# Hybrid layer: state-space scan, sigmoid attention, gated mixing, output projection, layer norm

A Trainium2 kernel in Tile, and a series of changes to it. Each change is traced through the code, then its result is given.

The kernel projects 512 token columns and 16 meta columns, held as a high part `Xh` and a low part `Xl`, against weight chunks that `load_upto` fetches and `prep_upto` splits in the same way. `mm3` adds three products per pair into PSUM accumulators from `acc_p`, and each unit's `finish` function evacuates them when the next `slot` begins. Every slot of the projection units issues eight pieces of matmuls, and before each piece `run_fillers` issues the scheduled fillers whose offset has come: parameter steps, state-space stages and attention stages. These fillers share tagged buffers such as `X1`, `X2`, `aux` and `aux2`, which hand their slots on in the order of the first writes. The framework adds the semaphores for every dependence between engines, so the order in which stages are emitted is what the code must get right.

## The inputs

The reference program's inputs, by name, type and shape:

~~~text
x: float32 [1, 512, 2048]
meta_tokens: float32 [16, 2048]
w_in: float32 [1, 2048, 6144]
ssm_lambda_re: float32 [1, 64, 64]
ssm_lambda_im: float32 [1, 64, 64]
ssm_log_dt: float32 [1, 64]
ssm_b_re: float32 [1, 64, 64, 16]
ssm_b_im: float32 [1, 64, 64, 16]
ssm_c_re: float32 [1, 64, 16, 64]
ssm_c_im: float32 [1, 64, 16, 64]
ssm_d: float32 [1, 64, 16]
w_glu: float32 [1, 1024, 2048]
b_glu: float32 [1, 2048]
w_branch_ssm: float32 [1, 1024, 2048]
w_branch_sb: float32 [1, 1024, 2048]
w_gate: float32 [1, 2048, 4096]
b_gate: float32 [1, 4096]
w_out: float32 [1, 2048, 2048]
ln_gain: float32 [1, 2048]
ln_bias: float32 [1, 2048]
~~~

## The kernel

This version passes the check below. Parts that the changes do not touch are left out, as marked.

~~~python
from contextlib import ExitStack
import concourse.bass as bass
import concourse.tile as tile
from concourse import mybir
from concourse._compat import with_exitstack
F32 = mybir.dt.float32
F32R = mybir.dt.float32r
BF16 = mybir.dt.bfloat16
I32 = mybir.dt.int32
ACTF = mybir.ActivationFunctionType
ALU = mybir.AluOpType
PSUM = bass.MemoryType.PSUM
DRAM = bass.MemoryType.DRAM
P = 128
D = 2048
KT = D // P
T = 8
NK = 66
MK = 2
L = T * NK
S = 512
SK = S // T
NM = T * MK
HALF = ((0, 256), (256, L))
LP = 576
NT = 8
NG = 8
HOLD = 7
ALPHA = 2.0 ** 0.25
EPS = 1e-5
RMAGIC = 12582912.0
# ... lines 32 to 52 left out
):
    nc = tc.nc
    V, A, PE, SP, G = nc.vector, nc.scalar, nc.tensor, nc.sync, nc.gpsimd
    def pool(name, bufs=1, space=None, side=None):
        kw = dict(name=name, bufs=bufs)
        if space is not None:
            kw["space"] = space
        else:
            kw["reuse_waits"] = "tile"
            if side is not None:
                kw["side"] = side
        st = ExitStack()
        p = st.enter_context(tc.tile_pool(**kw))
        return p, st
    dram = ctx.enter_context(tc.tile_pool(name="dram", bufs=1, space=DRAM))
    acc_p = ctx.enter_context(tc.tile_pool(name="acc", bufs=4, space=PSUM))
    aux_p = ctx.enter_context(tc.tile_pool(name="aux", bufs=2, space=PSUM))
    aux2_p = ctx.enter_context(tc.tile_pool(name="aux2", bufs=1, space=PSUM))
    const = ctx.enter_context(tc.tile_pool(name="const", bufs=1))
    top = ctx.enter_context(tc.tile_pool(name="top", bufs=1, side="right"))
    top.tile([P, 24], F32, name="toppad")
    raw_p = ctx.enter_context(tc.tile_pool(name="raw", bufs=3))
    hi_p = ctx.enter_context(tc.tile_pool(name="hi", bufs=3))
    lo_p = ctx.enter_context(tc.tile_pool(name="lo", bufs=3))
    NCH = wst.shape[0]
    use, at_, br_ = list(range(96)), 112, []
    for kind, _ in MIX_ORDER:
        n_ = 4 if kind == "g" else 2
        (use if kind == "g" else br_).extend(range(at_, at_ + n_))
        at_ += n_
    use += list(range(96, 112)) + br_ + list(range(at_, NCH))
    def tt(out, a, b, op, eng=V):
        eng.tensor_tensor(out, a, b, op)
    def split_lo(lo, src, hi):
        tt(lo, src, hi.bitcast(F32), ALU.subtract)
    def aux(two=False):
        if two:
            return aux2_p.tile([P, 1024], F32, name="aux2")
        return aux_p.tile([P, 512], F32, name="aux")
# ... lines 92 to 95 left out
    def load_upto(c):
        while issued[0] <= min(c, NCH - 1):
            t = raw_p.tile([P, 1024], F32, tag="raw", name="raw")
            SP.dma_start(out=t, in_=wst[use[issued[0]]])
            raws[issued[0]] = t
            issued[0] += 1
    def prep_upto(c):
        while prepped[0] <= min(c, NCH - 1):
# ... lines 104 to 106 left out
            h = hp.tile([P, 1024], F32R, tag="hi", name="whi")
            lo = lp.tile([P, 1024], F32R, tag="lo", name="wlo")
            A.copy(h, t)
            split_lo(lo, t, h)
            his[i], los[i] = h, lo
            prepped[0] += 1
    def mm3(o, ah, al, bh, bl, start, stop):
        PE.matmul(o, ah, bh, start=start, stop=False)
        PE.matmul(o, ah, bl, start=False, stop=False)
        PE.matmul(o, al, bh, start=False, stop=stop)
    jk = lambda ap, n: ap.rearrange("p (j k) -> p j k", k=n)
    nat = lambda ap: ap.rearrange("p (k j) -> p j k", j=T)
    ud = [dram.tile([P, L], F32, name=f"ud{i}") for i in range(NT)]
    zd = [dram.tile([P, S], F32, name=f"zd{i}") for i in range(NT)]
    gd = [dram.tile([P, S], F32, name=f"gd{i}") for i in range(NT)]
    od = [dram.tile([P, S], F32, name=f"od{i}") for i in range(NT)]
    gtd = [dram.tile([P, S], F32, name=f"gtd{i}") for i in range(2 * KT)]
    sd = [dram.tile([16, NG * 240], F32, name=f"sd{i}") for i in range(NT)]
    pvd = [dram.tile([T, 64, 64], F32, name=f"pvd{r}") for r in range(2)]
# ... lines 126 to 129 left out
    def run_fillers():
        while fillers and fillers[0][0] <= piece[0]:
            fillers.pop(0)[1]()
    def schedule(items):
        fillers.extend((piece[0] + p_, f) for p_, f in items)
        fillers.sort(key=lambda t: t[0])
    def slot(pieces, finish=None, chunks=1, ahead=2):
        c = ctr[0]
        prep_upto(c + chunks - 1 + ahead)
        while pend:
            pend.pop(0)()
        h = [his.pop(c + x) for x in range(chunks)]
        lo = [los.pop(c + x) for x in range(chunks)]
        if chunks == 1:
            h, lo = h[0], lo[0]
        for k, f in enumerate(pieces):
            if k == 5 and ahead:
                load_upto(c + chunks - 1 + ahead + 3)
            run_fillers()
            f(h, lo)
            piece[0] += 1
        ctr[0] += chunks
        if finish is not None:
            pend.append(finish)
    with tc.manual_schedule():
        xp, x_st = pool("x", side="left")
        xp.tile([P, 48], F32, name="xpad")
        Xh = xp.tile([P, KT, LP], F32R, name="Xh")
        Xl = xp.tile([P, KT, LP], F32R, name="Xl")
        cp, c_st = pool("ssmc", side="right")
        ma, ma_st = pool("mainA", side="right")
        tp, t_st = pool("tmp", side="right")
        lr = tp.tile([P, P], F32, name="lr")
        li = tp.tile([P, P], F32, name="li")
        dt = tp.tile([P, P], F32, name="dt")
        xts = {}
        def load_x(c, n):
            xt = tp.tile([P, 2, L], F32, tag="xt", bufs=4, name="xt")
            SP.dma_start(out=xt[:, 0:n, :], in_=xT[:, c:c + n, :])
            xts[c] = xt[:, 0:n, :], n
            for e in range(1, n):
                xts[c + e] = xt[:, e:e + 1, :], 0
        def split_x(c):
            x, n = xts[c]
            r = x[:, 0, :].rearrange("p (j k) -> p j k", k=NK)[:, :, MK:NK]
            h, lo = jk(Xh[:, c, 0:S], SK), jk(Xl[:, c, 0:S], SK)
            A.copy(h, r)
            if n:
                m = x.rearrange("p c (j k) -> p c j k", k=NK)[:, :, :, 0:MK]
                mh_, ml_ = (t[:, c:c + n, S:L].rearrange("p c (j k) -> p c j k", k=MK) for t in (Xh, Xl))
                A.copy(mh_, m)
            split_lo(lo, r, h)
            if n:
                split_lo(ml_, m, mh_)
        held[3] = (tp, tp)
        first, last_ = slice(0, 256), slice(256, 1024)
        def load_part(c, cs_):
            if c not in raws:
                raws[c] = raw_p.tile([P, 1024], F32, tag="raw", name="raw")
            SP.dma_start(out=raws[c][:, cs_], in_=wst[c][:, cs_])
        def prep_part(c, cs_):
            if c not in his:
                his[c] = hi_p.tile([P, 1024], F32R, tag="hi", name="whi")
                los[c] = lo_p.tile([P, 1024], F32R, tag="lo", name="wlo")
            A.copy(his[c][:, cs_], raws[c][:, cs_])
            split_lo(los[c][:, cs_], raws[c][:, cs_], his[c][:, cs_])
        load_x(0, 1)
        load_part(0, first)
# ... lines 198 to 202 left out
        load_x(4, 2)
        for t_, src in ((dt, ldt), (lr, lam[0]), (li, lam[1])):
            SP.dma_start(out=t_, in_=src)
        load_x(6, 2)
# ... lines 207 to 213 left out
        ident = const.tile([P, P], F32, name="ident")
        sgn2 = const.tile([P, 2], F32, name="sgn2")
        sgn, nsgn = sgn2[:, 0:1], sgn2[:, 1:2]
        bg = const.tile([P, 16], F32, name="bg")
        bga = const.tile([P, 32], F32, name="bga")
        masku = const.tile([P, P], F32, name="masku")
        maskl = const.tile([P, P], F32, name="maskl")
        def load_const():
            SP.dma_start(out=ident, in_=cid)
            SP.dma_start(out=sgn2, in_=csgn)
            SP.dma_start(out=bg, in_=bglu)
            SP.dma_start(out=bga, in_=bgate)
            SP.dma_start(out=masku, in_=cmask)
        one = const.tile([P, 1], F32, name="one")
        G.memset(one, 1.0)
        nt_ = [0]
        def tmp(e, tag="g"):
            nt_[0] += 1
            return tp.tile([P, P], F32, tag="ds" + tag, bufs=11 if tag == "v" else 6, name=f"ds{nt_[0]}")
        def ts(o, a, s1, s2, op0, op1, e=V):
            e.tensor_scalar(o, a, s1, s2, op0, op1)
        def stt(o, a, s, b, op0, op1, e=V):
            if e is V:
                e.scalar_tensor_tensor(o, a, s, b, op0, op1)
            else:
                t = tp.tile([P, P], F32, tag="sttg", bufs=2, name="sttg")
                e.tensor_single_scalar(t, a, s, op0)
                tt(o, t, b, op1, e)
        def vexp(o, x0, e, tag):
            x = tmp(e, tag)
            ts(x, x0, -200.0, 100.0, ALU.max, ALU.min, e)
            yield
            n = tmp(e, tag)
            ts(n, x, 1.4426950408889634, RMAGIC, ALU.mult, ALU.add, e)
            yield
            ts(n, n, -RMAGIC, 0.0, ALU.add, ALU.add, e)
            yield
            r = tmp(e, tag)
            stt(r, n, -0.693359375, x, ALU.mult, ALU.add, e)
            yield
            stt(r, n, 2.12194440e-4, r, ALU.mult, ALU.add, e)
            yield
            q = tmp(e, tag)
            ts(q, r, 1.0 / 5040, 0.0, ALU.mult, ALU.add, e)
            yield
            for k, c in enumerate((1.0 / 720, 1.0 / 120, 1.0 / 24, 1.0 / 6, 0.5, 1.0)):
                stt(q, q, c, r, ALU.add, ALU.mult, e)
                yield
            n1 = tmp(e, tag)
            ts(n1, n, -126.0, 127.0, ALU.max, ALU.min, e)
            yield
            n2 = tmp(e, tag)
            tt(n2, n, n1, ALU.subtract, e)
            yield
            ts(n2, n2, -126.0, 127.0, ALU.max, ALU.min, e)
            yield
            s1 = tp.tile([P, P], I32, tag="ib", bufs=4, name="s1")
            ts(s1, n1, 127.0, 8388608.0, ALU.add, ALU.mult, e)
            yield
            s2 = tp.tile([P, P], I32, tag="ib", bufs=4, name="s2")
            ts(s2, n2, 127.0, 8388608.0, ALU.add, ALU.mult, e)
            yield
            stt(q, q, 1.0, s1.bitcast(F32), ALU.add, ALU.mult, e)
            yield
            tt(o, q, s2.bitcast(F32), ALU.mult, e)
            yield
        def vsincos(so, co, th, e, tag):
            n = tmp(e, tag)
            ts(n, th, 0.6366197723675814, RMAGIC, ALU.mult, ALU.add, e)
# ... lines 283 to 357 left out
        def cmul(orr, oi, ar, ai, br, bi, shape, e):
# ... lines 359 to 363 left out
            if e not in cmt:
                if e is G:
                    cmt[e] = [hs[:, 256 * (k % 2):256 * (k % 2 + 1)] for k in range(4)]
                else:
                    t = [tp.tile([P, 2, L], F32, tag="xt", bufs=4, name=f"cmv{k}") for k in range(2)]
# ... lines 369 to 379 left out
        def power_table(tr, ti, n, w, e):
            m = 1
            while m < n:
                c = min(m, n - m)
                yield from cmul(
                    tr[:, m + 1:m + 1 + c, :], ti[:, m + 1:m + 1 + c, :],
                    tr[:, 1:1 + c, :], ti[:, 1:1 + c, :],
# ... lines 387 to 391 left out
        mag = tp.tile([P, P], F32, name="mag")
        sn = tp.tile([P, P], F32, name="sn")
        cs = tp.tile([P, P], F32, name="cs")
        th = tp.tile([P, P], F32, name="th")
        be1 = cp.tile([P, T, 64], F32, name="be1")
        be2 = cp.tile([P, T, 64], F32, name="be2")
        frc = cp.tile([P, 64, 2], F32, name="frc")
        fic = cp.tile([P, 64, 2], F32, name="fic")
        mg8 = cp.tile([P, 64], F32, name="mg8")
        ebr = cp.tile([P, T, 64], F32, name="ebr")
        ebi = cp.tile([P, T, 64], F32, name="ebi")
        ear = cp.tile([P, 9, 64], F32, name="ear")
        eai = cp.tile([P, 9, 64], F32, name="eai")
        d0 = cp.tile([P, NG, NK], F32, name="d0")
        ut = cp.tile([P, NG * NK + 64], F32, name="ut")
        hs = cp.tile([P, NG * NK + 64], F32, name="hs")
        zer = tp.tile([16, 112], F32, name="zer")
        def params_a():
            yield from vexp(dt, dt, V, "m")
            tt(mag, lr, dt, ALU.mult)
            tt(th, li, dt, ALU.mult)
            yield
        def params_v():
            gens = [vsincos(sn, cs, th, V, "v"), vexp(mag, mag, V, "m")]
            while gens:
                for g in list(gens):
                    try:
                        next(g)
                    except StopIteration:
                        gens.remove(g)
                yield
        def params_g():
            tt(mg8, mag[:, 0:64], mag[:, 0:64], ALU.mult, G)
            tt(mg8, mg8, mg8, ALU.mult, G)
            tt(mg8, mg8, mg8, ALU.mult, G)
            yield from params_e()
        def params_w():
            pwr = tp.tile([P, T + 1, P], F32, name="pwr")
            pwi = tp.tile([P, T + 1, P], F32, name="pwi")
            V.memset(pwr[:, 0, :], 1.0)
            V.memset(pwi[:, 0, :], 0.0)
            tt(pwr[:, 1, :], mag, cs, ALU.mult)
            tt(pwi[:, 1, :], mag, sn, ALU.mult)
            yield
            den, d2, rden, nr, e1, e2 = (tmp(V, "m") for _ in range(6))
            fr = tp.tile([P, P], F32, name="fr")
            fi = tp.tile([P, P], F32, name="fi")
            tt(den, lr, lr, ALU.mult)
            tt(d2, li, li, ALU.mult)
            tt(den, den, d2, ALU.add)
            yield
            V.reciprocal(rden, den)
            ts(nr, pwr[:, 1, :], -1.0, 0.0, ALU.add, ALU.add)
            yield
            tt(fr, nr, lr, ALU.mult)
# ... lines 447 to 465 left out
            pvt = tp.tile([P, 2, L], F32, tag="xt", bufs=4, name="pvt")
# ... lines 467 to 475 left out
        def params_e():
# ... lines 477 to 479 left out
            for step in range(6):
# ... lines 481 to 483 left out
                u1r, u1i = tmp(G)[:, 0:64], tmp(G)[:, 0:64]
                yield from cmul(u1r, u1i, u0r, u0i, u0r, u0i, [P, 64], G)
                u0r, u0i = u1r, u1i
            G.tensor_copy(ear[:, 1, :], u0r)
            G.tensor_copy(eai[:, 1, :], u0i)
            yield from power_table(ebr, ebi, T - 1, 64, G)
            yield from power_table(ear, eai, 8, 64, G)
        def drain(g):
            for _ in g:
                pass
        G.memset(zer, 0.0)
        G.memset(d0, 0.0)
        G.memset(ut[:, NG * NK:], 0.0)
        G.memset(hs[:, NG * NK:], 0.0)
        for t_, v_ in ((ebr, 1.0), (ebi, 0.0), (ear, 1.0), (eai, 0.0)):
            G.memset(t_[:, 0, :], v_)
        def steps(g, at, end, n):
            def one_(g=g):
                next(g, None)
            return [(at + ((end - at) * k) // n, one_) for k in range(n)] + [(end, lambda: drain(g))]
        gv_, gw_ = params_v(), params_w()
        pvt_ = []
        def store_pv():
            for src, dst in pvt_:
                SP.dma_start(out=dst.rearrange("j g p -> g j p"), in_=src)
        schedule(
            [(18, lambda: [SP.dma_start(out=sd[i].rearrange("c (g t) -> c g t", t=240)[:, :, 0:112],
                                            in_=zer[:, None, :].to_broadcast([16, NG, 112]))
                           for i in range(NT)])]
            + steps(params_a(), 3, 10, 22)
            + [(7, lambda: ts(maskl, masku, -1.0, 1.0, ALU.mult, ALU.add, G))]
            + steps(gv_, 10, 26, 52)
            + [(26, lambda: drain(params_g()))]
            + steps(gw_, 27, 54, 37)
            + [(55, store_pv)]
        )
        mp = None
        def open_main():
            nonlocal mp
            t_st.close()
            mp, st = pool("mainB", side="right")
            at = []
            for nm in ("h", "l"):
                at.append(mp.tile([P, 5, 256], F32R, name=f"at{nm}"))
            return st, at
        def tb(nm, shape, dt_=F32, bufs=1):
            return mp.tile(shape, dt_, tag=nm, bufs=bufs, name=nm)
        def ta(nm, shape, dt_=F32, bufs=1):
            return ma.tile(shape, dt_, tag=nm, bufs=bufs, name=nm)
        tiles = [{} for _ in range(NT)]
        def ssm_load(i):
            gs = slice(NG * i, NG * (i + 1))
            W = tiles[i]
            def f1():
                pp = tb("X1", [P, 2, NG, 64])
                W["pr"], W["pi"] = pp[:, 0], pp[:, 1]
                for r in range(2):
                    SP.dma_start(
                        out=pp[:, r].rearrange("p g q -> p (g q)"),
                        in_=bass.AP(pvd[r].tensor, pvd[r].offset + NG * 64 * i, [[4096, T], [0, 16], [1, NG * 64]]),
                    )
            def f2():
                bb_ = tb("X2", [P, 2, NG, 64])
                W["br"], W["bi"] = bb_[:, 0], bb_[:, 1]
                W["dd"] = tb("dd", [32, NG, 16])
                SP.dma_start(out=W["dd"], in_=dsk[:, gs, :])
                SP.dma_start(out=bb_, in_=brep[:, :, gs, :])
                cb = tb("cb", [P, 4, NG, 16])
                SP.dma_start(out=cb, in_=cbst[:, :, gs, :])
                for k, nm in enumerate(("c1", "c2", "b1", "b2")):
                    W[nm] = cb[:, k]
            def f3():
                ec = W["ec"] = tb("ec", [P, NG, 72])
                es = W["es"] = tb("es", [P, NG, 72])
                t1, t2 = tb("tA", [P, NG, 72]), tb("tB", [P, NG, 72])
                sh = [P, NG, 9, 8]
                v4 = lambda t: t.rearrange("p g (a b) -> p g a b", b=8)
                va = lambda t: t[:, :, gs].rearrange("p a g -> p g a")[:, :, :, None].to_broadcast(sh)
                vb = lambda t: t[:, :, gs].rearrange("p b g -> p g b")[:, :, None, :].to_broadcast(sh)
                tt(v4(t1), va(ear), vb(ebr), ALU.mult)
                tt(v4(t2), va(eai), vb(ebi), ALU.mult)
                tt(ec, t1, t2, ALU.subtract)
                t3, t4 = tb("tA", [P, NG, 72]), tb("tB", [P, NG, 72])
                tt(v4(t3), va(ear), vb(ebi), ALU.mult)
                tt(v4(t4), va(eai), vb(ebr), ALU.mult)
                tt(es, t3, t4, ALU.add)
            return f1, f2, f3
        def ssm_stages(i):
            gs = slice(NG * i, NG * (i + 1))
            W = tiles[i]
            def s0():
                SP.dma_start(
                    out=ut[:, 0:NG * NK],
                    in_=bass.AP(ud[i].tensor, ud[i].offset, [[NK, T], [L, P], [1, NK]]),
                )
            def s1():
                vt = W["vt"] = tb("vt", [P, NG, 2, 64])
                t1, t2 = tb("tA", [P, NG, 64]), tb("tB", [P, NG, 64])
# ... lines 582 to 587 left out
                tt(vt[:, :, 1, :], t3, t4, ALU.add)
            def s1b():
                bb = W["bb"] = tb("bb", [P, NG, 2, 16])
                t5 = tb("tA", [P, NG, 2, 16])
# ... lines 592 to 596 left out
                tt(dd, dd, ident[0:32, None, 0:16].to_broadcast([32, NG, 16]), ALU.mult)
            def s2(k):
                def f():
                    if k == 0:
                        W["ot"] = tb("ot", [P, NG, T, 16])
                        W["o2"] = tb("X1", [P, NG, T, 16])
                    if k < 2:
                        o, c, b = ((W["ot"], "c1", be1), (W["o2"], "c2", be2))[k]
                        tt(
                            o,
                            W[c][:, :, None, :].to_broadcast([P, NG, T, 16]),
                            b[:, :, gs].rearrange("p t g -> p g t")[:, :, :, None].to_broadcast([P, NG, T, 16]),
                            ALU.mult,
                        )
                    else:
                        tt(W["ot"], W["ot"], W["o2"], ALU.add)
                return f
            def s3():
                r = aux(True)
                rv = r[0:32, 0:512].rearrange("p (g t) -> p g t", t=64)
# ... lines 617 to 622 left out
                W["rv"] = rv
            def s3b():
                rv = W["rv"]
                sev = tb("X1", [32, NG, 64])
# ... lines 627 to 631 left out
                )
            def s4():
                W["mt"] = tb("X2", [P, NG, P])
                SP.dma_start(
# ... lines 636 to 656 left out
            def s5b():
                w1, w2 = W["w"]
                tt(w1, w1, w2, ALU.add)
                zz = W["zz"] = tb("zz", [P, NG, NK])
                fl = lambda t: t.rearrange("p g k -> p (g k)")
                V.tensor_tensor_scan(fl(zz), fl(d0), fl(w1), 0.0, ALU.mult, ALU.add)
# ... lines 663 to 671 left out
            def s7():
                yp = aux(True).rearrange("p (g t) -> p g t", t=P)
                for g in range(NG):
                    PE.matmul(
                        yp[:, g, 0:SK], W["ot"][:, g].rearrange("p t c -> p (t c)"),
                        hs[:, g * NK + MK - 1:g * NK + MK - 1 + SK], start=True, stop=False,
                    )
                    PE.matmul(
                        yp[:, g, 0:SK], W["mt"][:, g, :],
                        ut[:, g * NK + MK:g * NK + MK + SK], start=False, stop=True,
                    )
                W["yp"] = yp
            def s7b():
                y = W["y"] = tb("zz", [P, NG, SK])
                A.copy(y, W["yp"][:, :, 0:SK])
            def s8():
                y = W["y"]
                t1 = tb("tA", [P, NG, SK])
                tt(t1, y, y, ALU.mult)
                V.tensor_scalar(t1, t1, 0.044715, 1.0, ALU.mult, ALU.add)
                tt(t1, t1, y, ALU.mult)
                sg = W["sg"] = tb("tB", [P, NG, SK])
                A.activation(sg, t1, ACTF.Sigmoid, scale=1.5957691216057308)
            def s9():
                z = tb("tA", [P, NG, SK])
                tt(z, W["y"], W["sg"], ALU.mult)
                A.dma_start(
                    out=bass.AP(zd[i].tensor, zd[i].offset, [[SK, T], [S, P], [1, SK]]),
                    in_=z.rearrange("p g k -> p (g k)"),
                )
            a = [(13, s1), (16, s1b), (20, s2(0)), (24, s2(1)), (26, s2(2)), (38, s3), (40, s3b), (46, s4)]
            if i == 0:
                a = [(24, s1), (27, s1b), (29, s2(0)), (31, s2(1)), (33, s2(2)), (44, s3), (46, s3b), (52, s4)]
            return [(0, s0)] + a + [
                (50, s5), (52, s5a), (55, s5b), (57, s5c), (66, s7), (69, s7b), (71, s8), (74, s9)]
        SCALE = 1.0 / float(P) ** 0.5
        NKEY = [16 + 128 * (b + 1) for b in range(4)]
        KOFF = [0, 144, 416, 816]
        heads = {}
        def att_stages(h):
            hd = heads[h]
            W = {}
            ev = []
            def evac(dst, src):
                A.copy(dst[0], src)
                ev.append((dst, src))
            def evb():
                for dst, src in ev:
                    split_lo(dst[1], src, dst[0])
                ev.clear()
            def v1():
                vp = aux()
                for m in range(4):
                    PE.transpose(vp[:, m * P:(m + 1) * P], hd["vT"][:, 16 + m * P:16 + (m + 1) * P], ident)
                vh = W["vh"] = tb("vh", [P, 5, P], F32R)
                vl = W["vl"] = tb("vl", [P, 5, P], F32R)
                v4 = vp.rearrange("p (m d) -> p m d", d=P)
                evac([vh[:, 1:5, :], vl[:, 1:5, :]], v4)
            def v0():
                vp = aux()[0:16, 0:128]
                PE.transpose(vp, hd["vT"][:, 0:16], ident)
                evac([W["vh"][0:16, 0, :], W["vl"][0:16, 0, :]], vp)
                W["A"] = tb("Aall", [P, 1344])
            def zblk(b):
                def f():
                    n = NKEY[b]
                    qs = slice(128 * b, 128 * (b + 1))
                    cuts = [(0, 264), (264, 264)] if b == 3 else [(0, max(n, 256))]
                    sg = tb("sg", [P, L])
                    kp = tb("kp", [P, L], F32, 2)
                    for k0, kn in cuts:
                        o = aux()[:, 0:kn]
                        ks = slice(k0, k0 + kn)
                        PE.matmul(o, hd["qh"][:, qs], hd["kh"][:, ks], start=True, stop=False)
                        PE.matmul(o, hd["qh"][:, qs], hd["kl"][:, ks], start=False, stop=False)
                        PE.matmul(o, hd["ql"][:, qs], hd["kh"][:, ks], start=False, stop=True)
                        kn = min(kn, n - k0)
                        A.activation(kp[:, k0:k0 + kn], o[:, 0:kn], ACTF.Sigmoid, scale=-SCALE)
                        A.activation(sg[:, k0:k0 + kn], o[:, 0:kn], ACTF.Sigmoid, scale=SCALE)
                    W[b] = sg, kp
                return f
            def zb(b):
                def f():
                    n = NKEY[b]
                    sg, kp = W.pop(b)
                    ab = W["A"][:, KOFF[b]:KOFF[b] + n]
                    V.memset(ab[:, n - 1:n], 1.0)
                    dg = slice(n - 128, n)
                    tt(kp[:, dg], kp[:, dg], masku, ALU.max)
                    V.tensor_tensor_scan(
                        ab[:, 0:n - 1][:, ::-1], kp[:, 1:n][:, ::-1], one.to_broadcast([P, n - 1]), 1.0,
                        ALU.mult, ALU.mult,
                    )
                    tt(sg[:, dg], sg[:, dg], maskl, ALU.mult)
                    tt(ab, ab, sg[:, 0:n], ALU.mult)
                return f
            def trA(o, b, m):
                k0 = KOFF[b] + (0 if m == 0 else 16 + 128 * (m - 1))
                kn = 16 if m == 0 else 128
                PE.transpose(o, W["A"][:, k0:k0 + kn], ident)
            def t01():
                ps = aux()
                trA(ps[:, 0:128], 0, 1)
                trA(ps[:, 128:256], 1, 1)
                trA(ps[:, 256:384], 1, 2)
                evac([t[:, 1, :] for t in at], ps[:, 0:256])
                evac([t[:, 4, 128:256] for t in at], ps[:, 256:384])
            def t0():
                ps = aux()
                for b in range(4):
                    trA(ps[0:16, 128 * b:128 * (b + 1)], b, 0)
                evac([t[0:16, 2, :] for t in at], ps[0:16, 0:256])
                evac([t[0:16, 0, :] for t in at], ps[0:16, 256:512])
            def t23a():
                ps = aux()
                for m in (1, 2):
                    for b in (2, 3):
                        o = 256 * (m - 1) + 128 * (b - 2)
                        trA(ps[:, o:o + 128], b, m)
                evac([t[:, 1:3, :] for t in at], ps.rearrange("p (m q) -> p m q", q=256))
            def t23b():
                ps = aux()
                trA(ps[:, 0:128], 2, 3)
                trA(ps[:, 128:256], 3, 3)
                trA(ps[:, 256:384], 3, 4)
                evac([t[:, 3, :] for t in at], ps[:, 0:256])
                evac([t[:, 4, 128:256] for t in at], ps[:, 256:384])
            def av(hb):
                def f():
                    o = aux()
                    keys = [(0, 2), (1, 1), (2, 4)] if hb == 0 else [(m, m) for m in range(5)]
                    for x, (m, sl) in enumerate(keys):
                        r = slice(0, 16) if m == 0 else slice(0, P)
                        mm3(o[:, 0:256], W["vh"][r, m, :], W["vl"][r, m, :], at[0][r, sl, :], at[1][r, sl, :],
                            x == 0, x == len(keys) - 1)
                    W["o"] = o
                return f
            def avb(hb):
                def f():
                    o = W["o"]
                    if hb == 0:
                        W["og"] = ta("gsig", [P, S])
                    ks = slice(32 * hb, 32 * (hb + 1))
                    tt(jk(W["og"], SK)[:, :, ks], nat(o[:, 0:256]), jk(hd["gs"], SK)[:, :, ks], ALU.mult)
                    if hb == 1:
                        A.dma_start(out=od[h], in_=W["og"])
                return f
            return [(2, v1), (4, evb), (5, v0), (7, evb), (8, zblk(0)), (10, zb(0)), (11, zblk(1)), (14, zb(1)),
                    (15, zblk(2)), (18, zb(2)), (21, zblk(3)), (23, zb(3)), (28, t01), (30, evb), (32, t0), (34, evb),
                    (37, av(0)), (40, avb(0)), (42, t23a), (44, evb), (45, t23b), (47, evb), (53, av(1)), (58, avb(1))]
        def new_acc():
            return acc_p.tile([P, 512], F32, name="acc")
        def unit_full(finish, ahead=2):
            aa = [new_acc() for _ in range(2)]
            for half in range(2):
                def mk(kk, half=half):
                    def f(h, lo):
                        c = 8 * half + kk
                        ws = slice(kk * P, (kk + 1) * P)
                        for e, (x0, x1) in enumerate(HALF):
                            mm3(aa[e][:, 0:x1 - x0], h[:, ws], lo[:, ws], Xh[:, c, x0:x1], Xl[:, c, x0:x1],
                                c == 0, c == KT - 1)
                    return f
                slot([mk(kk) for kk in range(8)], (lambda: finish(aa)) if half else None, ahead=ahead)
        def unit_real(finish):
            a = new_acc()
            for half in range(2):
                def mk(kk, half=half):
                    def f(h, lo):
                        c = 8 * half + kk
                        ws = slice(kk * P, (kk + 1) * P)
                        mm3(a, h[:, ws], lo[:, ws], Xh[:, c, 0:S], Xl[:, c, 0:S],
                            c == 0, c == KT - 1)
                    return f
                slot([mk(kk) for kk in range(8)], (lambda: finish(a)) if half else None)
        def parts(t, aa):
            n = t[:, NM:L].rearrange("p (k j) -> p k j", j=T)
            kj = lambda ap, n_: ap.rearrange("p (j k) -> p k j", k=n_)
            yield n[:, :, 0:4], kj(aa[0][:, 0:256], SK)
            yield n[:, :, 4:8], kj(aa[1][:, 0:256], SK)
            yield t[:, 0:NM].rearrange("p (k j) -> p k j", j=T), kj(aa[1][:, 256:272], MK)
        late = [lambda c=c: split_x(c) for c in range(1, KT)]
        early = []
        def unit_pair(fa, fb):
            acs = [[new_acc() for _ in range(2)] for _ in range(2)]
            for half in range(2):
                def mk(kk, half=half):
                    def f(h, lo):
                        c = 8 * half + kk
                        ws = slice(kk * P, (kk + 1) * P)
                        for x in range(2):
                            for e, (x0, x1) in enumerate(HALF):
                                mm3(acs[x][e][:, 0:x1 - x0], h[x][:, ws], lo[x][:, ws],
                                    Xh[:, c, x0:x1], Xl[:, c, x0:x1], c == 0, c == KT - 1)
                    return f
                slot([mk(kk) for kk in range(8)], (lambda: (fa(acs[0]), fb(acs[1]))) if half else None,
                     chunks=2, ahead=0)
        schedule([(k, lambda c=c: load_x(c, 2)) for k, c in ((2, 8), (3, 10), (4, 12), (6, 14))]
                 + [(max(c - 2, 0), late[c - 1]) for c in range(2, KT)]
                 + [(0, lambda: load_upto(2)), (1, lambda: load_upto(3)), (2, load_const), (5, lambda: prep_upto(2)),
                    (6, lambda: prep_upto(3)), (9, lambda: load_upto(5)), (11, lambda: prep_upto(4)),
                    (13, lambda: load_upto(7)), (14, lambda: prep_upto(5))])
        at = None
        for i in range(NT):
            def fin_u(aa, i=i):
                u = ta("us", [P, L])
                uj = jk(u, NK)[:, ::-1, :]
                A.copy(uj[:, 0:4, MK:NK], jk(aa[0][:, 0:256], SK))
                A.copy(uj[:, 4:8, MK:NK], jk(aa[1][:, 0:256], SK))
                A.copy(uj[:, :, 0:MK], jk(aa[1][:, 256:272], MK))
                A.dma_start(out=ud[i], in_=u)
            def fin_g(a, i=i):
                t = ta("gsig", [P, S])
                A.activation(t, a, ACTF.Sigmoid)
                g_ = ta("gs", [P, S], F32, 2)
                tt(g_, a, t, ALU.mult)
                heads.setdefault(i, {})["gs"] = g_
            def fin_v(aa, i=i):
                v = ta("vT", [P, L])
                for d, a in parts(v, aa):
                    A.copy(d, a)
                heads.setdefault(i, {})["vT"] = v
            def fin_k(aa, i=i):
                kh, kl = ta("kh", [P, L], F32R), ta("kl", [P, L], F32R)
                for (d, a), (l_, _) in zip(parts(kh, aa), parts(kl, aa)):
                    A.copy(d, a)
                    split_lo(l_, a, d)
                heads[i]["kh"], heads[i]["kl"] = kh, kl
            def fin_q(a, i=i):
                qh, ql = ta("qh", [P, S], F32R), ta("ql", [P, S], F32R)
                kj = lambda ap: ap.rearrange("p (k j) -> p k j", j=T)
                ak = a.rearrange("p (j k) -> p k j", k=SK)
                A.copy(kj(qh), ak)
                split_lo(kj(ql), ak, kj(qh))
                heads[i]["qh"], heads[i]["ql"] = qh, ql
            if i == 0:
                unit_pair(fin_u, fin_v)
                unit_real(fin_g)
            else:
                unit_full(fin_u)
                unit_real(fin_g)
# ... lines 913 to 917 left out
            if i == 0:
                mb_st, at = open_main()
                f1, f2, f3 = ssm_load(0)
                schedule([(3, f2), (4, f1), (46, f3), (17, lambda: [V.tensor_copy(a[:, 4, 0:128], d0[:, 0:2, 0:64]) for a in at])])
            schedule(ssm_stages(i) + att_stages(i))
            if i < NT - 1:
                f1, f2, f3 = ssm_load(i + 1)
                schedule([(54, f1), (61, f3), (72, f2)])
        def fin_gs(a, j):
            t = zst["p"].tile([P, S], F32, tag="gsg", bufs=2, name="gsg") if zst else ta("us", [P, L])[:, 0:S]
            A.activation(t, a, ACTF.Sigmoid)
            tt(t, a, t, ALU.mult)
            A.dma_start(out=gd[j], in_=t)
        zst = {}
        def load_z(j):
            if not zst:
# ... lines 934 to 938 left out
                zst["h"] = zst["p"].tile([P, NT, S], F32R, name="zh")
                zst["l"] = zst["p"].tile([P, NT, S], F32R, name="zl")
            t = zst["p"].tile([P, S], F32, tag="zt", bufs=1, name="zt")
            SP.dma_start(out=t, in_=zd[j])
            A.copy(zst["h"][:, j, :], t)
            split_lo(zst["l"][:, j, :], t, zst["h"][:, j, :])
        schedule([(80 + 6 * j, lambda j=j: load_z(j)) for j in range(NT)])
        for j in range(NT):
            unit_real(lambda a, j=j: fin_gs(a, j))
        run_fillers()
        assert not fillers
        zh, zl = zst["h"], zst["l"]
        sh_ = zst["so"].tile([P, NT, S], F32R, name="sh")
        sl_ = zst["so"].tile([P, NT, S], F32R, name="sl")
        tmpl = lambda nm, b=1: zst["p"].tile([P, S], F32, tag=nm, bufs=b, name=nm)
        def fin_gate(a, j):
            t = tmpl("gsg", 2)
            A.activation(t, a, ACTF.Sigmoid, bias=bga[:, j:j + 1])
            A.dma_start(out=gtd[j], in_=t)
# ... lines 958 to 964 left out
        mh = mp_.tile([P, KT, S], F32R, name="mh")
        ml = mp_.tile([P, KT, S], F32R, name="ml")
        ohp, oh_st = pool("oh", side="left")
        oh_ = ohp.tile([P, NT, S], F32R, name="oh")
        ol_ = ohp.tile([P, NT, S], F32R, name="ol")
        def unit_act(src, finish):
            a = new_acc()
            def mk(kk):
                def f(h, lo):
                    ws = slice(kk * P, (kk + 1) * P)
                    mm3(a, h[:, ws], lo[:, ws], src[0][:, kk, :], src[1][:, kk, :], kk == 0, kk == 7)
                return f
            slot([mk(kk) for kk in range(8)], lambda: finish(a))
        hold = {}
        def fin_ga(a, j):
            hold["a"] = a
            hold["t2"] = tmpl("zt")
            SP.dma_start(out=hold["t2"], in_=gd[j])
# ... lines 983 to 990 left out
        def load_o(j):
            t = ohp.tile([P, S], F32, tag="otl", bufs=1, name="otl")
            SP.dma_start(out=t, in_=od[j])
            A.copy(oh_[:, j, :], t)
            split_lo(ol_[:, j, :], t, oh_[:, j, :])
# ... lines 996 to 1003 left out
        def load_gates(j):
            g = gts[j] = ctp.tile([P, 2, S], F32, tag="gt", bufs=3, name="gt")
            for e in range(2):
                SP.dma_start(out=g[:, e, :], in_=gtd[KT * e + j])
        def fin_ys(a, j):
            g = gts[j]
            tt(g[:, 0, :], a, g[:, 0, :], ALU.mult)
        def fin_yb(a, j):
            g = gts.pop(j)
            tt(g[:, 1, :], a, g[:, 1, :], ALU.mult)
            tt(g[:, 0, :], g[:, 0, :], g[:, 1, :], ALU.add)
            A.copy(mh[:, j, :], g[:, 0, :])
            split_lo(ml[:, j, :], g[:, 0, :], mh[:, j, :])
# ... lines 1017 to 1034 left out
        xs = [fp.tile([P, D], F32, name=f"xs{t}") for t in range(4)]
        bs = [fp.tile([P, 4, 6], F32, name=f"bs{t}") for t in range(4)]
        gain = fp.tile([P, D], F32, name="gain")
        bias = fp.tile([P, D], F32, name="bias")
        xro, oro = xr.rearrange("(k j) d -> j k d", j=T), out[0].rearrange("(k j) d -> j k d", j=T)
        def load_xs(t):
            for y in range(2):
                SP.dma_start(out=xs[t][SK * y:SK * (y + 1), :], in_=xro[2 * t + y])
# ... lines 1043 to 1045 left out
        wu = fp.tile([P, 1], F32, name="wu")
        def fin_out(a, n, t):
            ns = slice(512 * n, 512 * (n + 1))
            V.scalar_tensor_tensor(xs[t][:, ns], xs[t][:, ns], ALPHA, a, ALU.mult, ALU.add)
        def stats(n, t):
            V.bn_stats(bs[t][:, n, :], xs[t][:, 512 * n:512 * (n + 1)])
        def ln(t):
            ag = fp.tile([P, 2], F32, tag="ag", bufs=2, name="ag")
            V.bn_aggr(ag, bs[t].rearrange("p n s -> p (n s)"))
            v = fp.tile([P, 1], F32, tag="v", bufs=2, name="v")
            V.tensor_scalar(v, ag[:, 1:2], EPS, 0.0, ALU.add, ALU.add)
            sq_ = fp.tile([P, 1], F32, tag="sq", bufs=2, name="sq_")
            A.activation(sq_, v, ACTF.Sqrt)
            r = fp.tile([P, 1], F32, tag="r", bufs=2, name="r")
            e = fp.tile([P, 1], F32, tag="e", bufs=2, name="e")
# ... lines 1061 to 1071 left out
            for k, c_ in enumerate(cols):
# ... lines 1073 to 1076 left out
                for y in range(2):
                    (A if t == 3 and y else SP).dma_start(out=oro[2 * t + y][:, d], in_=xs[t][SK * y:SK * (y + 1), d])
        def out_piece(aa, t, e, q, x=None):
            def f(h, lo):
                if x is not None:
                    h, lo = h[x], lo[x]
                c = 2 * q + e
                ws = slice(512 * e, 512 * (e + 1))
                ts_ = slice(P * t, P * (t + 1))
                mm3(aa[t], mh[:, c, ts_], ml[:, c, ts_], h[:, ws], lo[:, ws], c == 0, c == KT - 1)
            return f
        for n in range(4):
# ... lines 1089 to 1093 left out
            for q in range(8 if n < 3 else 8 - HOLD):
                def fin(n=n, aa=aa):
                    for t in range(4):
                        fin_out(aa[t], n, t)
                        stats(n, t)
# ... lines 1099 to 1114 left out
MIX_ORDER = []
# ... lines 1116 to 1132 left out
def kernel(x, meta_tokens, w_in, ssm_lambda_re, ssm_lambda_im, ssm_log_dt,
# ... lines 1134 to 1144 left out
    def units(w):
        k, m = w.shape
        return w.reshape(k // 1024, 8, P, m // P, P).transpose(3, 0, 2, 1, 4).reshape(m // P, k // 1024, P, 1024)
# ... lines 1148 to 1175 left out
    rep = lambda a: np.tile(a.transpose(2, 0, 1), (T, 1, 1))
# ... lines 1177 to 1192 left out
    args = [nc.dram_tensor(k, a.shape, _mybir.dt.from_np(a.dtype), kind="ExternalInput").ap() for k, a in arrays.items()]
    args.append(nc.dram_tensor("out", (1, S, D), F32, kind="ExternalOutput").ap())
# ... lines 1195 to 1199 left out
~~~

## The check

Each version is built for the chip and then run in the instruction-level simulator with its race detector on. The run must end, and the outputs must be finite and agree with the reference within bounds. A version can fail by a data race (a PSUM bank conflict among them), a semaphore race, a deadlock, NaN or inf, wrong values, a read of memory that it has not written, or a refusal by the build. The simulator fills memory that was never written with NaN and refuses most reads of bytes that still belong to an earlier tile. Tile gives a tile its slot at its first write; tiles of one tag take their slots in the order in which the code first writes them, while other ready work may be reordered; a deadlock over slots is found when the kernel is built.

## Change 1, to the kernel above

~~~diff
--- before.py
+++ after.py
@@ -21,7 +21,7 @@
 S = 512
 SK = S // T
 NM = T * MK
-HALF = ((0, 256), (256, L))
+HALF = ((0, 272), (272, L))
 LP = 576
 NT = 8
 NG = 8
@@ -172,11 +172,11 @@
         def split_x(c):
             x, n = xts[c]
             r = x[:, 0, :].rearrange("p (j k) -> p j k", k=NK)[:, :, MK:NK]
-            h, lo = jk(Xh[:, c, 0:S], SK), jk(Xl[:, c, 0:S], SK)
+            h, lo = jk(Xh[:, c, NM:L], SK), jk(Xl[:, c, NM:L], SK)
             A.copy(h, r)
             if n:
                 m = x.rearrange("p c (j k) -> p c j k", k=NK)[:, :, :, 0:MK]
-                mh_, ml_ = (t[:, c:c + n, S:L].rearrange("p c (j k) -> p c j k", k=MK) for t in (Xh, Xl))
+                mh_, ml_ = (t[:, c:c + n, 0:NM].rearrange("p c (j k) -> p c j k", k=MK) for t in (Xh, Xl))
                 A.copy(mh_, m)
             split_lo(lo, r, h)
             if n:
@@ -407,10 +407,9 @@
         hs = cp.tile([P, NG * NK + 64], F32, name="hs")
         zer = tp.tile([16, 112], F32, name="zer")
         def params_a():
-            yield from vexp(dt, dt, V, "m")
-            tt(mag, lr, dt, ALU.mult)
-            tt(th, li, dt, ALU.mult)
-            yield
+            yield from vexp(dt, dt, G, "g")
+            tt(mag, lr, dt, ALU.mult, G)
+            tt(th, li, dt, ALU.mult, G)
         def params_v():
             gens = [vsincos(sn, cs, th, V, "v"), vexp(mag, mag, V, "m")]
             while gens:
@@ -510,12 +509,11 @@
             [(18, lambda: [SP.dma_start(out=sd[i].rearrange("c (g t) -> c g t", t=240)[:, :, 0:112],
                                             in_=zer[:, None, :].to_broadcast([16, NG, 112]))
                            for i in range(NT)])]
-            + steps(params_a(), 3, 10, 22)
-            + [(7, lambda: ts(maskl, masku, -1.0, 1.0, ALU.mult, ALU.add, G))]
-            + steps(gv_, 10, 26, 52)
-            + [(26, lambda: drain(params_g()))]
-            + steps(gw_, 27, 54, 37)
-            + [(55, store_pv)]
+            + [(2, lambda: drain(params_a())), (3, lambda: ts(maskl, masku, -1.0, 1.0, ALU.mult, ALU.add, G))]
+            + steps(gv_, 19, 35, 40)
+            + [(35, lambda: drain(params_g()))]
+            + steps(gw_, 35, 60, 37)
+            + [(61, store_pv)]
         )
         mp = None
         def open_main():
@@ -699,9 +697,9 @@
                     out=bass.AP(zd[i].tensor, zd[i].offset, [[SK, T], [S, P], [1, SK]]),
                     in_=z.rearrange("p g k -> p (g k)"),
                 )
-            a = [(13, s1), (16, s1b), (20, s2(0)), (24, s2(1)), (26, s2(2)), (38, s3), (40, s3b), (46, s4)]
+            a = [(13, s1), (16, s1b), (20, s2(0)), (24, s2(1)), (26, s2(2)), (34, s3), (36, s3b), (39, s4)]
             if i == 0:
-                a = [(24, s1), (27, s1b), (29, s2(0)), (31, s2(1)), (33, s2(2)), (44, s3), (46, s3b), (52, s4)]
+                a = [(24, s1), (27, s1b), (29, s2(0)), (31, s2(1)), (33, s2(2)), (37, s3), (39, s3b), (42, s4)]
             return [(0, s0)] + a + [
                 (50, s5), (52, s5a), (55, s5b), (57, s5c), (66, s7), (69, s7b), (71, s8), (74, s9)]
         SCALE = 1.0 / float(P) ** 0.5
@@ -840,7 +838,7 @@
                     def f(h, lo):
                         c = 8 * half + kk
                         ws = slice(kk * P, (kk + 1) * P)
-                        mm3(a, h[:, ws], lo[:, ws], Xh[:, c, 0:S], Xl[:, c, 0:S],
+                        mm3(a, h[:, ws], lo[:, ws], Xh[:, c, NM:L], Xl[:, c, NM:L],
                             c == 0, c == KT - 1)
                     return f
                 slot([mk(kk) for kk in range(8)], (lambda: finish(a)) if half else None)
@@ -876,9 +874,9 @@
             def fin_u(aa, i=i):
                 u = ta("us", [P, L])
                 uj = jk(u, NK)[:, ::-1, :]
-                A.copy(uj[:, 0:4, MK:NK], jk(aa[0][:, 0:256], SK))
+                A.copy(uj[:, 0:4, MK:NK], jk(aa[0][:, NM:272], SK))
                 A.copy(uj[:, 4:8, MK:NK], jk(aa[1][:, 0:256], SK))
-                A.copy(uj[:, :, 0:MK], jk(aa[1][:, 256:272], MK))
+                A.copy(uj[:, :, 0:MK], jk(aa[0][:, 0:NM], MK))
                 A.dma_start(out=ud[i], in_=u)
             def fin_g(a, i=i):
                 t = ta("gsig", [P, S])
@@ -899,10 +897,8 @@
                 heads[i]["kh"], heads[i]["kl"] = kh, kl
             def fin_q(a, i=i):
                 qh, ql = ta("qh", [P, S], F32R), ta("ql", [P, S], F32R)
-                kj = lambda ap: ap.rearrange("p (k j) -> p k j", j=T)
-                ak = a.rearrange("p (j k) -> p k j", k=SK)
-                A.copy(kj(qh), ak)
-                split_lo(kj(ql), ak, kj(qh))
+                A.copy(nat(qh), jk(a, SK))
+                split_lo(nat(ql), jk(a, SK), nat(qh))
                 heads[i]["qh"], heads[i]["ql"] = qh, ql
             if i == 0:
                 unit_pair(fin_u, fin_v)
@@ -922,7 +918,7 @@
             schedule(ssm_stages(i) + att_stages(i))
             if i < NT - 1:
                 f1, f2, f3 = ssm_load(i + 1)
-                schedule([(54, f1), (61, f3), (72, f2)])
+                schedule([(45, f1), (61, f3), (72, f2)])
         def fin_gs(a, j):
             t = zst["p"].tile([P, S], F32, tag="gsg", bufs=2, name="gsg") if zst else ta("us", [P, L])[:, 0:S]
             A.activation(t, a, ACTF.Sigmoid)
~~~

The change puts the meta columns first in `Xh` and `Xl`, moves the cut in `HALF`, rewrites `fin_u` and `fin_q`, runs `params_a` on GpSimd, and reschedules several stages. Two things are to be checked: whether `parts` reads the accumulator columns that the new layout writes, and whether the `X1` tile of `f1` is first written after the current index's last `X1` tile.

With `HALF` at `((0, 272), (272, L))`, `unit_pair` writes columns 0 to 271 of each pair's first accumulator and 0 to 255 of its second. The meta columns are `Xh[:, c, 0:NM]`, so their products land in `aa[0][:, 0:16]`. `fin_u` is rewritten to this and runs first, on `acs[0]`. `fin_v` follows on `acs[1]` through `parts`, which the diff leaves alone: it yields `aa[0][:, 0:256]`, `aa[1][:, 0:256]`, then `aa[1][:, 256:272]`. The last names 16 columns of `acs[1][1]` that no matmul of the unit writes, and `A.copy(d, a)` reads them.

The first yield also takes 16 meta and 240 real columns for groups 0 to 3. All 256 are written, so that fault shows only in compared values, and the unwritten read is met first.

`X1` has one slot. Its tiles come in the order `o2`, first written by `s2(1)` at 24 or 31, `sev` in `s3b` at 36 or 39, and the next index's `pp` in `f1` at 45. That place holds, but `fin_v` reads unwritten PSUM.

Verdict: it reads memory that it has not written, or goes out of bounds.

Result: the version read memory that it had not written, or went out of bounds.

~~~text
RuntimeError: Attempt to read data for psum tensor acc_251 (id: 4) accessed memory that's uninitialized
~~~

## Change 2, to the kernel above

~~~diff
--- before.py
+++ after.py
@@ -153,7 +153,6 @@
             pend.append(finish)
     with tc.manual_schedule():
         xp, x_st = pool("x", side="left")
-        xp.tile([P, 48], F32, name="xpad")
         Xh = xp.tile([P, KT, LP], F32R, name="Xh")
         Xl = xp.tile([P, KT, LP], F32R, name="Xl")
         cp, c_st = pool("ssmc", side="right")
@@ -816,9 +815,11 @@
                     if hb == 1:
                         A.dma_start(out=od[h], in_=W["og"])
                 return f
+            y = 6 if h == 0 else 4 if h == NT - 1 else 0
             return [(2, v1), (4, evb), (5, v0), (7, evb), (8, zblk(0)), (10, zb(0)), (11, zblk(1)), (14, zb(1)),
-                    (15, zblk(2)), (18, zb(2)), (21, zblk(3)), (23, zb(3)), (28, t01), (30, evb), (32, t0), (34, evb),
-                    (37, av(0)), (40, avb(0)), (42, t23a), (44, evb), (45, t23b), (47, evb), (53, av(1)), (58, avb(1))]
+                    (15, zblk(2)), (18, zb(2)), (21, zblk(3)), (23, zb(3)), (28 + y, t01), (30 + y, evb), (32 + y, t0), (34 + y, evb),
+                    (40 + y, av(0)), (43 + y, avb(0)), (44 + y, t23a), (46 + y, evb), (47 + y, t23b), (49 + y, evb),
+                    (57 + y, av(1)), (60 + y, avb(1))]
         def new_acc():
             return acc_p.tile([P, 512], F32, name="acc")
         def unit_full(finish, ahead=2):
~~~

The change removes the `xpad` tile from the `x` pool and moves the later attention stages back, by an amount that depends on the head. Two things are to be checked: whether nothing depends on the space that `xpad` described ahead of `Xh` and `Xl`, and whether each `aux` tile of the moved stages can get a slot without waiting on a read emitted behind it.

`xp.tile([P, 48], F32, name="xpad")` keeps no handle, so no line can write or read that tile. `Xh` and `Xl` are reached through their own names, and their views count columns inside the tile. A different start changes no index, and the left pool needs no more space than before.

`aux_p` has two slots. Each moved `aux` tile and the stage of its last read are `t01` 28 and `evb` 30, `t0` 32 and `evb` 34, `av(0)` 40 and `avb(0)` 43, `t23a` 44 and `evb` 46, `t23b` 47 and `evb` 49, `av(1)` 57 and `avb(1)` 60, each plus `y`. Every tile is read out before the next of them is first written, so each wait points backwards.

The shared `at` keeps its order as well: `av(0)` reads slots 1, 2 and 4 before `t23a` and `t23b` overwrite them, and every `evb` precedes the `av` that reads its low parts. With `y` at 6 the last moved offset is 66, ahead of `s9` at 74. `og` takes the one `gsig` slot at 43 plus `y`; the next index's `fin_g` writes and reads its own `gsig` tile at 32, after two units of 16 pieces, so that order is unchanged too.

Verdict: it passes the check.

Result: the version passed the check.

## Change 3, to the kernel above

~~~diff
--- before.py
+++ after.py
@@ -510,12 +510,11 @@
             [(18, lambda: [SP.dma_start(out=sd[i].rearrange("c (g t) -> c g t", t=240)[:, :, 0:112],
                                             in_=zer[:, None, :].to_broadcast([16, NG, 112]))
                            for i in range(NT)])]
-            + steps(params_a(), 3, 10, 22)
-            + [(7, lambda: ts(maskl, masku, -1.0, 1.0, ALU.mult, ALU.add, G))]
-            + steps(gv_, 10, 26, 52)
-            + [(26, lambda: drain(params_g()))]
-            + steps(gw_, 27, 54, 37)
-            + [(55, store_pv)]
+            + [(2, lambda: drain(params_a())), (3, lambda: ts(maskl, masku, -1.0, 1.0, ALU.mult, ALU.add, G))]
+            + steps(gv_, 19, 35, 40)
+            + [(35, lambda: drain(params_g()))]
+            + steps(gw_, 35, 60, 37)
+            + [(61, store_pv)]
         )
         mp = None
         def open_main():
@@ -699,9 +698,9 @@
                     out=bass.AP(zd[i].tensor, zd[i].offset, [[SK, T], [S, P], [1, SK]]),
                     in_=z.rearrange("p g k -> p (g k)"),
                 )
-            a = [(13, s1), (16, s1b), (20, s2(0)), (24, s2(1)), (26, s2(2)), (38, s3), (40, s3b), (46, s4)]
+            a = [(13, s1), (16, s1b), (20, s2(0)), (24, s2(1)), (26, s2(2)), (34, s3), (36, s3b), (39, s4)]
             if i == 0:
-                a = [(24, s1), (27, s1b), (29, s2(0)), (31, s2(1)), (33, s2(2)), (44, s3), (46, s3b), (52, s4)]
+                a = [(24, s1), (27, s1b), (29, s2(0)), (31, s2(1)), (33, s2(2)), (37, s3), (39, s3b), (42, s4)]
             return [(0, s0)] + a + [
                 (50, s5), (52, s5a), (55, s5b), (57, s5c), (66, s7), (69, s7b), (71, s8), (74, s9)]
         SCALE = 1.0 / float(P) ** 0.5
~~~

The change drains `params_a` at one piece, moves `maskl` earlier and `params_v`, `params_g`, `params_w` and `store_pv` later, and brings `s3`, `s3b` and `s4` forward. Two things are to be checked: whether the parameter steps still run in dependency order and end before `open_main` closes `tp`, and whether `s3`, `s3b` and `s4` still follow the stages whose tiles and slots they need.

`drain(params_a())` at offset 2 emits `dt`, `mag` and `th`, whose inputs SP loaded before the first piece. `load_const` is at 2, and `maskl` at 3 reads `masku` after it. `steps(gv_, 19, 35, 40)` drains at 35, `drain(params_g())` stands at 35, and `steps(gw_, 35, 60, 37)` begins at 35. `fillers.sort` compares offsets only and is stable, so list order decides: `params_v`, `params_g`, `params_w`, then `store_pv` at 61. For `i == 0` four units of 16 pieces precede `open_main`: `unit_pair`, `unit_real(fin_g)`, and those that `fin_k` and `fin_q` need. Offset 61 falls within 64 pieces, so `tp` is still open.

`s2(2)` is at 26, or 33 for `i == 0`. `s3`, `s3b` and `s4` follow at 34, 36, 39, or at 37, 39, 42, before `s5` at 50. `sev` takes the one `X1` slot after `s2(2)` has read `o2`, and `f1` takes it at 54. `s3` takes the one `aux2` slot long after the previous index's `s7b` read `yp`. `mt` of `s4` is ready for `s7` at 66.

Verdict: it passes the check.

Result: the version passed the check.

## Change 4, on top of change 3

This one passes the check and is taken as given; some later changes start from it.

~~~diff
--- before.py
+++ after.py
@@ -21,7 +21,7 @@
 S = 512
 SK = S // T
 NM = T * MK
-HALF = ((0, 256), (256, L))
+HALF = ((0, 272), (272, L))
 LP = 576
 NT = 8
 NG = 8
@@ -172,11 +172,11 @@
         def split_x(c):
             x, n = xts[c]
             r = x[:, 0, :].rearrange("p (j k) -> p j k", k=NK)[:, :, MK:NK]
-            h, lo = jk(Xh[:, c, 0:S], SK), jk(Xl[:, c, 0:S], SK)
+            h, lo = jk(Xh[:, c, NM:L], SK), jk(Xl[:, c, NM:L], SK)
             A.copy(h, r)
             if n:
                 m = x.rearrange("p c (j k) -> p c j k", k=NK)[:, :, :, 0:MK]
-                mh_, ml_ = (t[:, c:c + n, S:L].rearrange("p c (j k) -> p c j k", k=MK) for t in (Xh, Xl))
+                mh_, ml_ = (t[:, c:c + n, 0:NM].rearrange("p c (j k) -> p c j k", k=MK) for t in (Xh, Xl))
                 A.copy(mh_, m)
             split_lo(lo, r, h)
             if n:
@@ -839,16 +839,15 @@
                     def f(h, lo):
                         c = 8 * half + kk
                         ws = slice(kk * P, (kk + 1) * P)
-                        mm3(a, h[:, ws], lo[:, ws], Xh[:, c, 0:S], Xl[:, c, 0:S],
+                        mm3(a, h[:, ws], lo[:, ws], Xh[:, c, NM:L], Xl[:, c, NM:L],
                             c == 0, c == KT - 1)
                     return f
                 slot([mk(kk) for kk in range(8)], (lambda: finish(a)) if half else None)
         def parts(t, aa):
-            n = t[:, NM:L].rearrange("p (k j) -> p k j", j=T)
-            kj = lambda ap, n_: ap.rearrange("p (j k) -> p k j", k=n_)
-            yield n[:, :, 0:4], kj(aa[0][:, 0:256], SK)
-            yield n[:, :, 4:8], kj(aa[1][:, 0:256], SK)
-            yield t[:, 0:NM].rearrange("p (k j) -> p k j", j=T), kj(aa[1][:, 256:272], MK)
+            n = t[:, NM:L].rearrange("p (k j) -> p j k", j=T)
+            yield n[:, 0:4, :], jk(aa[0][:, NM:272], SK)
+            yield n[:, 4:8, :], jk(aa[1][:, 0:256], SK)
+            yield t[:, 0:NM].rearrange("p (k j) -> p j k", j=T), jk(aa[0][:, 0:NM], MK)
         late = [lambda c=c: split_x(c) for c in range(1, KT)]
         early = []
         def unit_pair(fa, fb):
@@ -875,9 +874,9 @@
             def fin_u(aa, i=i):
                 u = ta("us", [P, L])
                 uj = jk(u, NK)[:, ::-1, :]
-                A.copy(uj[:, 0:4, MK:NK], jk(aa[0][:, 0:256], SK))
+                A.copy(uj[:, 0:4, MK:NK], jk(aa[0][:, NM:272], SK))
                 A.copy(uj[:, 4:8, MK:NK], jk(aa[1][:, 0:256], SK))
-                A.copy(uj[:, :, 0:MK], jk(aa[1][:, 256:272], MK))
+                A.copy(uj[:, :, 0:MK], jk(aa[0][:, 0:NM], MK))
                 A.dma_start(out=ud[i], in_=u)
             def fin_g(a, i=i):
                 t = ta("gsig", [P, S])
@@ -898,10 +897,8 @@
                 heads[i]["kh"], heads[i]["kl"] = kh, kl
             def fin_q(a, i=i):
                 qh, ql = ta("qh", [P, S], F32R), ta("ql", [P, S], F32R)
-                kj = lambda ap: ap.rearrange("p (k j) -> p k j", j=T)
-                ak = a.rearrange("p (j k) -> p k j", k=SK)
-                A.copy(kj(qh), ak)
-                split_lo(kj(ql), ak, kj(qh))
+                A.copy(nat(qh), jk(a, SK))
+                split_lo(nat(ql), jk(a, SK), nat(qh))
                 heads[i]["qh"], heads[i]["ql"] = qh, ql
             if i == 0:
                 unit_pair(fin_u, fin_v)
@@ -921,7 +918,7 @@
             schedule(ssm_stages(i) + att_stages(i))
             if i < NT - 1:
                 f1, f2, f3 = ssm_load(i + 1)
-                schedule([(54, f1), (61, f3), (72, f2)])
+                schedule([(45, f1), (61, f3), (72, f2)])
         def fin_gs(a, j):
             t = zst["p"].tile([P, S], F32, tag="gsg", bufs=2, name="gsg") if zst else ta("us", [P, L])[:, 0:S]
             A.activation(t, a, ACTF.Sigmoid)
~~~

## Change 5, on top of change 3

~~~diff
--- before.py
+++ after.py
@@ -407,10 +407,9 @@
         hs = cp.tile([P, NG * NK + 64], F32, name="hs")
         zer = tp.tile([16, 112], F32, name="zer")
         def params_a():
-            yield from vexp(dt, dt, V, "m")
-            tt(mag, lr, dt, ALU.mult)
-            tt(th, li, dt, ALU.mult)
-            yield
+            yield from vexp(dt, dt, G, "g")
+            tt(mag, lr, dt, ALU.mult, G)
+            tt(th, li, dt, ALU.mult, G)
         def params_v():
             gens = [vsincos(sn, cs, th, V, "v"), vexp(mag, mag, V, "m")]
             while gens:
@@ -698,9 +697,9 @@
                     out=bass.AP(zd[i].tensor, zd[i].offset, [[SK, T], [S, P], [1, SK]]),
                     in_=z.rearrange("p g k -> p (g k)"),
                 )
-            a = [(13, s1), (16, s1b), (20, s2(0)), (24, s2(1)), (26, s2(2)), (34, s3), (36, s3b), (39, s4)]
+            a = [(13, s1), (16, s1b), (20, s2(0)), (24, s2(1)), (26, s2(2)), (38, s3), (40, s3b), (46, s4)]
             if i == 0:
-                a = [(24, s1), (27, s1b), (29, s2(0)), (31, s2(1)), (33, s2(2)), (37, s3), (39, s3b), (42, s4)]
+                a = [(24, s1), (27, s1b), (29, s2(0)), (31, s2(1)), (33, s2(2)), (44, s3), (46, s3b), (52, s4)]
             return [(0, s0)] + a + [
                 (50, s5), (52, s5a), (55, s5b), (57, s5c), (66, s7), (69, s7b), (71, s8), (74, s9)]
         SCALE = 1.0 / float(P) ** 0.5
~~~

The change moves the arithmetic of `params_a` from the Vector engine to GpSimd with tag `g`, and returns `s3`, `s3b` and `s4` to their later offsets. Two things are to be checked: whether the `dsg`, `sttg` and `ib` slots suffice for `vexp` on GpSimd without a wait on a later read, and whether `params_v` reads `mag` and `th` only after GpSimd has written them.

`vexp` calls `tmp` for `x`, `n`, `r`, `q`, `n1` and `n2`, which is six tiles for the six slots of `dsg`. Its nine `stt` calls each take an `sttg` tile that `tensor_single_scalar` writes and the very next `tt` reads, both on GpSimd. With two slots, the third tile waits on a read emitted two calls earlier. `s1` and `s2` take two of the four `ib` slots. No wait points at a later read. The work is elementwise, and the Trainium skill says under "GPSIMD Engine Reference" that each core serves its own 16 partitions of every instruction.

`drain(params_a())` at offset 2 runs the generator to its end, so both products are emitted there although no `yield` follows them. `steps(gv_, 19, 35, 40)` emits the first read of `th` and `mag` from 19 on, and the dependence on these tiles makes the Vector engine wait for GpSimd.

`s3`, `s3b` and `s4` at 38, 40, 46, or 44, 46, 52, still follow `s2(2)`; `sev` precedes `f1` at 54, and `mt` precedes `s7` at 66.

Verdict: it passes the check.

Result: the version passed the check.

## Change 6, on top of change 4

~~~diff
--- before.py
+++ after.py
@@ -407,10 +407,9 @@
         hs = cp.tile([P, NG * NK + 64], F32, name="hs")
         zer = tp.tile([16, 112], F32, name="zer")
         def params_a():
-            yield from vexp(dt, dt, V, "m")
-            tt(mag, lr, dt, ALU.mult)
-            tt(th, li, dt, ALU.mult)
-            yield
+            yield from vexp(dt, dt, G, "g")
+            tt(mag, lr, dt, ALU.mult, G)
+            tt(th, li, dt, ALU.mult, G)
         def params_v():
             gens = [vsincos(sn, cs, th, V, "v"), vexp(mag, mag, V, "m")]
             while gens:
~~~

The change moves the `vexp` call and both products of `params_a` from the Vector engine to GpSimd, with temporaries under tag `g`. Two things are to be checked: whether the tiles that `vexp` keeps live fit the slots of `dsg`, `sttg` and `ib`, and whether `params_v` on the Vector engine sees finished values in `mag` and `th`.

`tmp` gives tag `dsg` six slots, and `vexp` asks for six tiles: `x`, `n`, `r`, `q`, `n1`, `n2`. The first GpSimd call to `vexp` therefore needs no slot twice. On GpSimd every `stt` splits into `tensor_single_scalar` into an `sttg` tile and a `tt` that reads it at once. There are two such calls on `r`, six in the loop over constants and one with `s1`: nine tiles over two slots, where each reuse waits on a `tt` already emitted. `s1` and `s2` use two of four `ib` slots. The tiles come from `tp` in SBUF, which GpSimd reads and writes, and no operand is in PSUM.

In the version it starts from, `drain(params_a())` stands at offset 2 and `steps(gv_, 19, 35, 40)` begins at 19. `drain` exhausts the generator, so `tt(mag, lr, dt, ALU.mult, G)` and `tt(th, li, dt, ALU.mult, G)` are both emitted at 2, after `vexp` has written `dt`. `params_v` reads `mag` and `th` as tiles with tracked writers, so the Vector engine waits on GpSimd's semaphore before it reads them.

Verdict: it passes the check.

Result: the version passed the check.

## Change 7, on top of change 4

~~~diff
--- before.py
+++ after.py
@@ -407,10 +407,9 @@
         hs = cp.tile([P, NG * NK + 64], F32, name="hs")
         zer = tp.tile([16, 112], F32, name="zer")
         def params_a():
-            yield from vexp(dt, dt, V, "m")
-            tt(mag, lr, dt, ALU.mult)
-            tt(th, li, dt, ALU.mult)
-            yield
+            yield from vexp(dt, dt, G, "g")
+            tt(mag, lr, dt, ALU.mult, G)
+            tt(th, li, dt, ALU.mult, G)
         def params_v():
             gens = [vsincos(sn, cs, th, V, "v"), vexp(mag, mag, V, "m")]
             while gens:
@@ -897,8 +896,10 @@
                 heads[i]["kh"], heads[i]["kl"] = kh, kl
             def fin_q(a, i=i):
                 qh, ql = ta("qh", [P, S], F32R), ta("ql", [P, S], F32R)
-                A.copy(nat(qh), jk(a, SK))
-                split_lo(nat(ql), jk(a, SK), nat(qh))
+                kj = lambda ap: ap.rearrange("p (k j) -> p k j", j=T)
+                ak = a.rearrange("p (j k) -> p k j", k=SK)
+                A.copy(kj(qh), ak)
+                split_lo(kj(ql), ak, kj(qh))
                 heads[i]["qh"], heads[i]["ql"] = qh, ql
             if i == 0:
                 unit_pair(fin_u, fin_v)
@@ -918,7 +919,7 @@
             schedule(ssm_stages(i) + att_stages(i))
             if i < NT - 1:
                 f1, f2, f3 = ssm_load(i + 1)
-                schedule([(45, f1), (61, f3), (72, f2)])
+                schedule([(54, f1), (61, f3), (72, f2)])
         def fin_gs(a, j):
             t = zst["p"].tile([P, S], F32, tag="gsg", bufs=2, name="gsg") if zst else ta("us", [P, L])[:, 0:S]
             A.activation(t, a, ACTF.Sigmoid)
~~~

The change moves `params_a` to GpSimd, writes the views of `fin_q` with `k` ahead of `j`, and schedules `f1` at offset 54 again. Two things are to be checked: whether `kj(qh)`, `kj(ql)` and `ak` pair each query element with the same accumulator column as `nat` and `jk` did, and whether the tiles of `vexp` on GpSimd fit the slots of `dsg`, `sttg` and `ib`.

`kj(qh)` splits `(k j)` with `j=T`, so its element `(k, j)` is `qh[8k + j]`, and `kj(ql)` indexes `ql` the same way. `ak` splits `(j k)` with `k=SK`, so its element `(k, j)` is `a[64j + k]`. `nat(qh)` and `jk(a, SK)` name the same two addresses for `(j, k)`. Only the order of the walk differs, the three new views are `[P, 64, 8]`, and all 512 columns of `a` are written by `unit_real` from `Xh[:, c, NM:L]`.

`vexp` takes six `dsg` tiles for six slots, and two of the four `ib` slots. Its nine `stt` calls put nine `sttg` tiles through two slots; each is read by the `tt` right behind its write, so a reuse waits on a read already emitted. The drain at offset 2 emits `mag` and `th` before `params_v` starts at 19, and the tracked dependence holds the Vector engine until GpSimd has written them.

`f1` at 54 comes after `sev` in `s3b` at 36 or 39, so the single `X1` slot is passed on in order.

Verdict: it passes the check.

Result: the version passed the check.
